# A change to a kernel

A Trainium2 kernel in raw Bass. Each change is traced through the code before it is run; then its result is given, and at the end why.

## The inputs

From the reference program:

~~~python
D_MODEL = 2048
BATCH = 1
SEQ = 1024
DEPTH = 1
DEC_BATCH = 1
DEC_SEQ = 64
PAST_LEN = 256
CHUNK = 64
E_POOL = 1024
N_POOL_GROUPS = 4
POOL_GROUP = E_POOL // N_POOL_GROUPS
POOL_WINDOWS = (2, 4, 8, 16)
POOL_BUF = max(POOL_WINDOWS) - 1
E_CONV = 1024
CONV_WIDTH = 3
CONV_BUF = CONV_WIDTH - 1
SPLIT_SIZES = (E_POOL, E_POOL, E_CONV, E_CONV, E_CONV, E_CONV, D_MODEL, D_MODEL)
IN_COLS = sum(SPLIT_SIZES)
SPLIT_IDX = tuple(int(i) for i in np.cumsum(SPLIT_SIZES)[:-1])
EPS = 1e-6
kernel_name = 'hybrid_pool_shortconv_gated_stream_step'
_drawn_inputs = setup_inputs
def setup_inputs(seed: int = 0) -> dict:
    key = jax.random.key(seed)
    ks = jax.random.split(key, 14)
    f32 = jnp.float32
    return {
        'x_prompt': jax.random.normal(ks[0], (BATCH, SEQ, D_MODEL), f32),
        'x_sample': jax.random.normal(ks[1], (DEC_BATCH, DEC_SEQ, D_MODEL), f32),
        'state_pool': jax.random.normal(ks[2], (DEPTH, DEC_BATCH, POOL_BUF, E_POOL), f32),
        'state_conv': jax.random.normal(ks[3], (DEPTH, DEC_BATCH, CONV_BUF, E_CONV), f32),
        'norm_g': 1.0 + 0.02 * jax.random.normal(ks[4], (DEPTH, D_MODEL), f32),
        'w_in': jax.random.normal(ks[5], (DEPTH, D_MODEL, IN_COLS), f32) * D_MODEL ** -0.5,
        'b_gate': 0.02 * jax.random.normal(ks[6], (DEPTH, 2 * D_MODEL), f32),
        'w_pool_mix': jax.random.normal(ks[7], (DEPTH, N_POOL_GROUPS, POOL_GROUP, POOL_GROUP), f32) * POOL_GROUP ** -0.5,
        'pool_scale': 1.0 + 0.02 * jax.random.normal(ks[8], (DEPTH, E_POOL), f32),
        'w_conv': jax.random.normal(ks[9], (DEPTH, CONV_WIDTH, E_CONV), f32) * CONV_WIDTH ** -0.5,
        'w_proj_pool': jax.random.normal(ks[10], (DEPTH, E_POOL, D_MODEL), f32) * E_POOL ** -0.5,
        'w_proj_conv': jax.random.normal(ks[11], (DEPTH, E_CONV, D_MODEL), f32) * E_CONV ** -0.5,
        'w_out': jax.random.normal(ks[12], (DEPTH, D_MODEL, D_MODEL), f32) * D_MODEL ** -0.5,
        'final_norm_g': 1.0 + 0.02 * jax.random.normal(ks[13], (D_MODEL,), f32),
    }
def setup_inputs(seed=0):
    import zlib
    import numpy as np
    out = dict(_drawn_inputs(seed))
    spreads = {}
    factors = {}
    for name, (base, spread) in spreads.items():
        noise = np.random.default_rng([zlib.crc32(name.encode()), seed]).standard_normal(out[name].shape)
        drawn = base * np.exp(spread * noise) if base else spread * noise
        out[name] = __import__('jax').numpy.asarray(drawn.astype(out[name].dtype))
    for name, factor in factors.items():
        out[name] = (out[name] * factor).astype(out[name].dtype)
    return out
~~~

## The kernel

This version passes the check below. Parts that the changes do not touch are left out, as marked.

~~~python
from contextlib import ExitStack
import concourse.bass as bass
from concourse import mybir
F32 = mybir.dt.float32
F32R = mybir.dt.float32r
ALU = mybir.AluOpType
ACT = mybir.ActivationFunctionType
P = 128
EPS = 1e-6
WINDOWS = (2, 4, 8, 16)
def bass_hybrid_stream_step(nc, x_prompt, x_sample, state_pool, state_conv, norm_g, w_in, b_gate,
                            w_pool_mix, pool_scale, w_conv, w_proj_pool, w_proj_conv, w_out,
                            final_norm_g, y_prompt, y_sample, new_pool_prompt, new_conv_prompt,
                            new_pool_sample, new_conv_sample):
    _, SEQ, D = x_prompt.shape
    DEC = x_sample.shape[1]
    E = w_proj_pool.shape[1]
# ... lines 18 to 20 left out
    GROUP = w_pool_mix.shape[2]
    HALO = POOL_BUF + CONV_BUF
    TOK = SEQ + DEC
    TH = TOK // 2
    HC = TH // 2
    A = 6 * P
    AH = A // 2
    B = TOK - A
    TT = -(-TOK // P)
# ... lines 30 to 33 left out
    KQ = 4
    NG = E // GROUP
    R = 4
    assert KD == 4 * KQ and KE == 2 * KQ and NG == len(WINDOWS) and GROUP == 2 * P
    assert TH % 4 == 0 and TOK % P == DEC == BT * P - B
    NQ = 7
    TARGET = ((0, 0), (1, 1), (0, 1), (0, 1), (1, 1), (0, 0), (1, 0))
    XA, ZA, V, BG, CG, ZB, GA = (k * NG for k in range(7))
    GB = GA + 2 * NG
    ORDER, KIND = [], []
    for i in range(NG):
        ORDER += [XA + i, GA + 2 * i, ZA + i, GA + 2 * i + 1]
        KIND += ["xa", "gate", "za", "gate"]
    for i in range(NG):
        ORDER += [V + i, CG + i, BG + i, ZB + i]
        KIND += ["v", "cg", "bg", "zb"]
    ORDER += [GB + i for i in range(2 * NG)]
    KIND += ["gate"] * (2 * NG)
    NIN = len(ORDER)
    NOUT = D // (2 * P)
    H0, H1, YA, YB, M0, M1 = range(6)
    SIZES = (NIN, NIN, NOUT, NOUT, NOUT, NOUT)
    FIRST = [sum(SIZES[:ph]) for ph in range(7)]
    NP = FIRST[6]
    NS = NQ * NP
    CONV0 = 4 * NG
    GB0 = 8 * NG
    NB = D // P
    def phase(g):
        return max(ph for ph in range(6) if FIRST[ph] <= g)
    def is_partial(g):
        return phase(g) in (H1, M1)
# ... lines 66 to 76 left out
    def ring(g):
        ph = phase(g)
        if ph in (H0, H1):
            return (g - (ph == H1)) % 3
        return (g - FIRST[ph] + (ph in (YA, YB, M1))) % 2
    def position(g):
        ph = phase(g)
        return (g - FIRST[ph] + (ph in (H0, M0))) % SIZES[ph]
    def is_kept(g):
        return g + 1 in (FIRST[H1], FIRST[M1])
    stored_after, n_stored = {}, [0, 0, 0]
    for g in range(FIRST[M1]):
        ph, j = phase(g), position(g)
        if ph == H1:
            k = {"gate": 1, "za": 2, "zb": 2}.get(KIND[j], 0)
        else:
            k = 0 if is_kept(g) else {H0: 1, YA: 1, YB: 3, M0: 1}[ph]
        n_stored[ring(g)] += 16 * k
        stored_after[g] = n_stored[ring(g)]
    with ExitStack() as ctx:
# ... lines 97 to 100 left out
        OPS_B = NQ * KQ * 2 * TH * 4
        PB_B = 2 * TOK * 4
        XE_N = POOL_BUF + SEQ + POOL_BUF + DEC
        U_N = CONV_BUF + SEQ + CONV_BUF + DEC
        XE_B = -(-2 * XE_N * 4 // 32) * 32
        DS_B = 2 * 2 * HC * 4
        PB0 = OPS_B
        XE0 = PB0 + 3 * PB_B
        WS0 = XE0 + XE_B
        DS0 = WS0 + XE_B
        MIX0 = DS0 + DS_B
        ARENA = DS0 + PB_B
# ... lines 113 to 115 left out
        def at(name, offset, shape, dt=F32):
            n = 4
            for k in shape:
                n *= k
            assert offset + n <= ARENA, name
            return nc.alloc_sbuf_tensor_at(name, [P, *shape], dt, offset=base + offset)
        ops = at("ops", 0, [NQ, KQ, 2, TH], F32R)
        ops_raw = [at(f"ops_raw{q}", q * KQ * 2 * TH * 4, [KQ, 2, TH]) for q in range(NQ)]
        pb = [at(f"pb{k}", PB0 + k * PB_B, [2, TOK]) for k in range(3)]
        xe = at("xe", XE0, [2, XE_N])
        ws = at("ws", WS0, [2, XE_N])
        za_sig = at("za_sig", WS0, [2, TOK])
        ds = at("ds", DS0, [2, 2, HC], F32R)
        mix_raw = at("mix_raw", DS0, [2, GROUP])
        mix_hi = at("mix_hi", MIX0, [2, GROUP], F32R)
        mix_lo = at("mix_lo", MIX0 + 2 * GROUP * 4, [2, GROUP], F32R)
        u = at("u", XE0, [2, U_N])
        zb_sig = at("zb_sig", XE0, [2, TOK])
        cv = at("cv", WS0, [2, U_N - CONV_BUF])
        gate = [at(f"gate{c}", PB0 + 2 * PB_B + c * TOK * 4, [TOK]) for c in range(2)]
        ma = [at(f"ma{c}", DS0 + c * TOK * 4, [TOK]) for c in range(2)]
# ... lines 137 to 145 stand in the diff
        vec_rows = at("vec_rows", TT * D * 4 + KE * TOK * 4 + D * 4, [P])
        state_rows = at("state_rows", TT * D * 4 + KE * TOK * 4 + D * 4 + P * 4, [E])
        h0raw = at("h0raw", PB0, [KE, TOK])
        t4 = at("t4", PB0 + KE * TOK * 4, [KQ, TH])
        junk = at("junk", DS0, [D])
        pb_first = at("pb_first", DS0, [2, TOK])
        OPM_B = NQ * KQ * 2 * AH * 4
        opm = at("opm", 0, [NQ, KQ, 2, AH], F32R)
        opm_raw = [at(f"opm_raw{q}", q * KQ * 2 * AH * 4, [KQ, 2, AH]) for q in range(NQ)]
        opb = at("opb", OPM_B, [KD, 2, B], F32R)
        opb_raw = [at(f"opb_raw{c}", OPM_B + c * KQ * 2 * B * 4, [KQ, 2, B]) for c in range(KQ)]
        assert OPM_B + KD * 2 * B * 4 <= PB0 + PB_B
        pbm = [at(f"pbm{k}", (XE0, PB0 + PB_B)[k], [2, A]) for k in range(2)]
        xcol = [at(f"xcol{k}", (PB0 + 2 * PB_B, DS0)[k], [AT, 2 * P]) for k in range(2)]
        sqj = at("sqj", DS0 + AT * 2 * P * 4, [2 * P])
        res = at("res", 0, [BT, D])
        assert BT * D * 4 <= 2 * KQ * 2 * AH * 4
        ob = at("ob", BT * D * 4, [2, B])
        fin = [at(f"fin{k}", BT * D * 4 + 2 * B * 4 + k * D * 4, [D]) for k in range(2)]
        fin_g = at("fin_g", WS0, [D])
# ... lines 166 to 175 left out
        ratio = tile("ratio", [NG, POOL_BUF])
        ssq = tile("ssq", [TT])
        var = tile("var", [TT])
        rstd = tile("rstd", [TT])
        power = tile("power", [TT])
        sums_a = tile("sums_a", [AT, NOUT])
        sums_b = tile("sums_b", [BT, NB])
        part = nc.dram_tensor("part", (NIN, P, 2 * TOK), F32, kind="Internal").ap()
        part_m = nc.dram_tensor("part_m", (NOUT, P, 2 * A), F32, kind="Internal").ap()
        gates = nc.dram_tensor("gates", (4 * NG, P, 2, TOK), F32, kind="Internal").ap()
        part_a = nc.dram_tensor("part_a", (NOUT, P, 2, TOK), F32, kind="Internal").ap()
        opq = {ph: nc.dram_tensor(f"opq{ph}", (P, 8, KQ, TH if ph < M0 else AH), F32, kind="Internal").ap()
               for ph in (H1, YA, YB, M0, M1)}
# ... lines 189 to 192 left out
        def bank(s):
# ... lines 194 to 196 left out
            if phase(g) < M0:
                return k, (0, 1), HC
            return (1, (0,), AH) if q in (1, 3) else (0, (k,), AH)
# ... lines 200 to 202 left out
        def out_tile(g):
            return pb_first if g == 0 else pbm[ring(g)] if g >= FIRST[M0] else pb[ring(g)]
        def target(s):
            g, q = divmod(s, NQ)
            c, th = TARGET[q]
            _, banks, n = bank(s)
            w = n * len(banks)
            return out_tile(g)[:, c, th * w:(th + 1) * w].rearrange("p (b n) -> p b n", n=n)
        def operand(ph):
            return (ops, ops_raw) if ph < M0 else (opm, opm_raw)
# ... lines 213 to 228 left out
        x_landed = [sem(f"x_landed{t}") for t in range(TT)]
        row_squared = sem("row_squared")
# ... lines 231 to 243 left out
        product_done = sem("product_done")
# ... lines 245 to 247 left out
        ops_lo = sem("ops_lo")
        ops_landed = [sem(f"ops_landed{k}") for k in range(NQ)]
        tb_landed = sem("tb_landed")
        tb_made = sem("tb_made")
        tb_stored = sem("tb_stored")
        pb_landed = [sem(f"pb_landed{k}") for k in range(3)]
        pb_stored = [sem(f"pb_stored{k}") for k in range(3)]
# ... lines 255 to 279 left out
        merged = sem("merged")
# ... lines 281 to 305 left out
        def weights_of(g, h):
            ph, j = phase(g), position(g)
            w, k0, c = {H0: lambda: (w_in, 0, ORDER[j]), H1: lambda: (w_in, E, ORDER[j]),
                        YA: lambda: (w_proj_pool, 0, j), YB: lambda: (w_proj_conv, 0, j),
                        M0: lambda: (w_out, 0, j), M1: lambda: (w_out, E, j)}[ph]()
# ... lines 311 to 328 left out
        NW = NS + 4 * NB
        def split_of(t, n):
            return t[:, n % R, :].rearrange("p (kt c) -> p kt c", c=P)
        def x_rows(t):
            return x_prompt[0, t * P:(t + 1) * P, :] if t < SEQ // P else x_sample[0]
        def y_rows(t):
            return y_prompt[0, t * P:(t + 1) * P, :] if t < SEQ // P else y_sample[0]
        def rows(t):
            return P if t < SEQ // P else DEC
        block = ctx.enter_context(nc.Block())
        SUMS = [(NQ * (FIRST[H0] + 4 + k) + 3, H1, k) for k in range(KQ)]
        SUMS += [(NQ * (FIRST[H1] + 4 * (k + 1)), YA, k) for k in range(KQ)]
        SUMS += [(NQ * (FIRST[H1] + CONV0 + 4 * (k + 1)) + 4, YB, k) for k in range(KQ)]
        SUMS += [(NQ * (FIRST[YB] + k + 1) + 1, (M0, M1)[k // KQ], k % KQ) for k in range(NOUT)]
        SUMS_AT = {s: e for e, (s, _, _) in enumerate(SUMS)}
# ... lines 344 to 350 stand in the diff
        h1_half = h1raw[:, :, :].rearrange("p (kt h) n -> p h kt n", h=2)
        B11, B12 = h0_half[:, 0, :, 0:TH], h0_half[:, 0, :, TH:TOK]
        B21, B22 = h0_half[:, 1, :, 0:TH], h0_half[:, 1, :, TH:TOK]
        T1, T2, T3, T4 = ops_raw[1][:, :, 1, :], ops_raw[2][:, :, 1, :], B12, t4[:, :, :]
        FIRST_SUMS = ((T1, B12, B11), (T2, B22, T1), (T4, B21, T2), (T3, B22, B12))
        FIRST_SOURCE = (B11, T1, T2, B22, T3, B21, T4)
        MADE = {1: 1, 2: 2, 6: 3, 4: 4}
        TURNED_0 = -(-TH // P)
        SETUP, SHARED = 4, 6
        stored_before = {}
        seen = [0, 0, 0]
        for g in range(FIRST[M1]):
            stored_before[g] = seen[ring(g)]
            seen[ring(g)] = stored_after[g]
        landed_after, n_landed = {}, [0, 0, 0]
        for g in range(NP):
            if is_partial(g) and not is_kept(g - 1):
                n_landed[ring(g)] += 16
                landed_after[g] = n_landed[ring(g)]
        def where(kind, i):
            return FIRST[H1] + [j for j in range(NIN) if KIND[j] == kind][i]
# ... lines 372 to 383 left out
        def _(sp):
            def load_weights(m):
                if m >= 2 * NP + 2 * NB:
                    return
                if m >= 3:
# ... lines 389 to 391 left out
                    elif h == 0:
# ... lines 393 to 397 left out
                else:
                    cb, kh = divmod(m - 2 * NP, 2)
                    src = w_out[0, kh * E:(kh + 1) * E, cb * P:(cb + 1) * P].rearrange("(kt p) c -> p kt c", p=P)
                    sp.dma_start(raw[:, m % 3, :].rearrange("p (kt c) -> p kt c", c=P), src) \
                        .then_inc(raw_landed[m % 3], 16)
            def load_partial(g):
                ph, j = phase(g), position(g)
                if ph == H1:
                    before = g - 3
                    kind, i = (KIND[j - 3], (j - 3 - CONV0) // 4) if j >= 3 else (None, 0)
                    if j < 3:
                        sp.wait_ge(pb_stored[ring(g)], stored_after[g - 4])
                    elif kind == "xa":
                        sp.wait_ge(dve_drained, dve_count[NQ * before + 6])
                    elif kind in ("v", "cg"):
                        sp.wait_ge(u_made, 2 * i + 2)
                    elif kind == "bg":
                        sp.wait_ge(q_made, 2 * i + 2)
                    else:
                        sp.wait_ge(pb_stored[ring(g)], stored_after[before])
                    sp.wait_ge(pb_stored[ring(j - 1)], stored_after[j - 1])
                    sp.dma_start(pb[ring(g)][:, :, :].rearrange("p c t -> p (c t)"), part[j]) \
                        .then_inc(pb_landed[ring(g)], 16)
                else:
                    if j == 1:
                        sp.wait_ge(pb_stored[ring(g)], stored_after[g - 3])
                    else:
                        sp.wait_ge(turned_back, 2 * (j - 2) + 2)
                    own = FIRST[M0] + j - 1
                    sp.wait_ge(pb_stored[ring(own)], stored_after[own])
# ... lines 428 to 458 stand in the diff
                if kt == 0:
                    sp.wait_ge(h1_stored, 64)
                    sp.wait_ge(ops_lo, NQ)
                else:
                    sp.wait_ge(tb_made, 4 * kt)
                sp.dma_start(tb_in[:, :, :], opq[H1][:, 0:4, kt, :]).then_inc(tb_landed, 16)
            def load_gate(k, c):
                i = 2 * k + c
                if i < 2:
                    sp.wait_ge(pb_stored[2], stored_before_gates)
                else:
                    sp.wait_ge(gated, i - 1)
                w = FIRST[H1] + ORDER.index(GA + k)
                sp.wait_ge(pb_stored[ring(w)], stored_after[w])
                sp.dma_start(gate[c][:, :], gates[k, :, c, :]).then_inc(gate_landed[c], 16)
            stored_before_gates = max(stored_after[g] for g in range(FIRST[YA]) if ring(g) == 2)
            def load_first_branch(j, c):
                i = 2 * j + c
                if i < 2:
                    sp.wait_ge(states_stored, 64)
                else:
                    sp.wait_ge(merged, i - 1)
                w = FIRST[YA] + j
                sp.wait_ge(pb_stored[ring(w)], stored_after[w])
                sp.dma_start(ma[c][:, :], part_a[j, :, c, :]).then_inc(ma_landed[c], 16)
            def load_mix(i):
# ... lines 485 to 498 stand in the diff
                src = x_prompt[0, 0:A, j * 2 * P:(j + 1) * 2 * P].rearrange("(t p) c -> p t c", p=P)
                sp.dma_start(xcol[k][:, :, :], src).then_inc(xcol_landed[k], 16)
            def load_last_tokens(c):
                if c == 0:
                    for k in range(2):
                        sp.wait_ge(pb_stored[k], stored_before[FIRST[M0] + k])
# ... lines 505 to 511 stand in the diff
                sp.wait_ge(product_done, NS - NQ + 2)
                for t in range(BT):
                    sp.dma_start(res[0:rows(AT + t), t, :], x_rows(AT + t)).then_inc(res_landed, 16)
            def load_final(t):
                if t < 2:
                    for k in range(2):
                        sp.wait_ge(spilled[k], 16 * (NOUT // 2))
                else:
                    sp.wait_ge(fin_stored[t % 2], 16 * (t // 2))
                sp.dma_start(fin[t % 2][:, :], spill[t * P:(t + 1) * P, :]).then_inc(fin_landed[t % 2], 16)
            for t in range(1, TT, 2):
                sp.dma_start(xn[0:rows(t), t, :], x_rows(t)).then_inc(x_landed[t], 16)
                if t == 1:
                    for r, src in ((V_B, b_gate[0].rearrange("(r c) -> r c", c=P)),
                                   (V_S, pool_scale[0].rearrange("(r c) -> r c", c=P)),
                                   (V_W, w_conv[0].rearrange("w (r c) -> (w r) c", c=P))):
                        sp.dma_start(vec_rows[r:r + src.shape[0], :], src).then_inc(rows_landed, 16)
# ... lines 529 to 532 left out
                        load_weights(m)
            for s in range(NS):
                g, q = divmod(s, NQ)
                ph, j = phase(g), g - FIRST[phase(g)]
                if q == 0:
                    load_weights(2 * g + 3)
                    if ph == M1:
                        load_x_columns(j)
                    if ph == H1 and j < CONV0 and j % 4 == 1:
                        load_mix(j // 4)
                    if g + 1 < NP and is_partial(g + 1) and not is_kept(g):
                        load_partial(g + 1)
                if ph in (YA, YB) and q < 2:
                    load_gate((ph - YA) * NOUT + j, q)
                    if ph == YB:
                        load_first_branch(j, q)
# ... lines 549 to 560 stand in the diff
                    load_last_tokens(j)
                if ph == M1 and q == 2 and j == KQ:
                    load_final_g()
                if s == NS - NQ + 4:
                    load_last_rows()
            for cb in range(NB):
                load_weights(2 * NP + 2 * cb + 3)
                load_weights(2 * NP + 2 * cb + 4)
                if cb == 1:
                    load_final(0)
                    load_final(1)
                if cb >= 4 and cb % 2 == 0 and cb // 2 < AT:
                    load_final(cb // 2)
            for k, t in enumerate(range(0, BT, 2)):
                sp.wait_ge(y_made_dve, k + 1)
                sp.dma_start(y_rows(AT + t), res[0:rows(AT + t), t, :]).then_inc(y_stored, 16)
            sp.wait_ge(y_stored, 16 * BT)
        @block.gpsimd
        def _(pool):
# ... lines 580 to 588 left out
            for i, w in enumerate(WINDOWS):
# ... lines 590 to 592 left out
            for t in range(TT):
# ... lines 594 to 597 left out
            for i in (0, 2, 1, 3):
                kq, th = divmod(i, 2)
                wait_second_copied(pool, TT if th == 1 else TURNED_0)
                pool.dma_start(opq[H1][:, i, :, :], h1_half[:, kq, :, th * TH:(th + 1) * TH]).then_inc(h1_stored, 16)
            def store_sums(e):
                _, ph, kt = SUMS[e]
                pool.wait_ge(tb_made, 4 * e + 4)
                pool.dma_start(opq[ph][:, 4:8, kt, :], ts[ph][:, :, :]).then_inc(tb_stored, 16)
            def store_blocks(g, ph, kt):
                n = TH if ph < M0 else AH
                own = pb[ring(g)]
                pool.dma_start(opq[ph][:, 0, kt, :], own[:, 0, 0:n]).then_inc(pb_stored[ring(g)], 16)
                store_sums([(p, k) for _, p, k in SUMS].index((ph, kt)))
                pool.dma_start(opq[ph][:, 2:4, kt, :], own[:, 1, 0:2 * n].rearrange("p (b n) -> p b n", n=n)) \
                    .then_inc(pb_stored[ring(g)], 16)
# ... lines 613 to 616 left out
            def store_pair(g):
                ph, j, k = phase(g), position(g), ring(g)
                if is_kept(g):
                    return
                if ph == H0:
                    whole_pair(g)
                    pool.dma_start(part[j], out_tile(g)[:, :, :].rearrange("p c t -> p (c t)")).then_inc(pb_stored[k], 16)
                if ph == H1 and KIND[j] == "gate":
                    i = ORDER[j] - GA
                    pool.wait_ge(gate_made, 2 * [x for x in range(NIN) if KIND[x] == "gate"].index(j) + 2)
                    pool.dma_start(gates[i], pb[k][:, :, :]).then_inc(pb_stored[k], 16)
                if ph == H1 and KIND[j] == "za":
                    i = ORDER[j] - ZA
                    pool.wait_ge(ya_made, 4 * i + 4)
                    store_blocks(g, YA, i)
                if ph == H1 and KIND[j] == "zb":
                    i = ORDER[j] - ZB
                    pool.wait_ge(yb_made, 2 * i + 2)
                    store_blocks(g, YB, i)
                if ph == YA:
                    pool.wait_ge(gated, 2 * j + 2)
                    pool.dma_start(part_a[j], pb[k][:, :, :]).then_inc(pb_stored[k], 16)
                if ph == YB:
                    pool.wait_ge(merged, 2 * j + 2)
                    store_blocks(g, (M0, M1)[j // KQ], j % KQ)
                    pool.dma_start(raw_b[:, 2 * j:2 * j + 2, :], pb[k][:, :, A:TOK]).then_inc(pb_stored[k], 16)
                if ph == M0:
                    whole_pair(g)
                    pool.dma_start(part_m[j], out_tile(g)[:, :, :].rearrange("p c t -> p (c t)")) \
                        .then_inc(pb_stored[k], 16)
                if ph == M1:
# ... lines 648 to 650 left out
            def store_states():
                pool.wait_ge(states_copied, 1)
                r = 0
                for dst in (new_pool_prompt, new_pool_sample, new_conv_prompt, new_conv_sample):
                    n = dst.shape[2]
                    pool.dma_start(dst[0, 0], so[r:r + n, :]).then_inc(states_stored, 16)
                    r += n
            for s in range(NS):
                g, q = divmod(s, NQ)
                ph, j = phase(g), g - FIRST[phase(g)]
                if q == 0 and g > 0:
                    if not (phase(g - 1) == H1 and KIND[g - 1 - FIRST[H1]] in ("za", "zb")):
# ... lines 663 to 665 left out
                    if ph == YA and j == 1:
# ... lines 667 to 669 left out
                if s - 2 in SUMS_AT and ph == H0:
# ... lines 671 to 678 left out
            nc.gpsimd.tensor_tensor(rstd[:, AT:TT], var[:, AT:TT], power[:, AT:TT], ALU.pow).then_inc(norm_step, 1)
# ... lines 680 to 683 left out
        def _(pe):
            def product(s):
# ... lines 686 to 689 left out
                if j == 0:
                    pe.wait_ge(ops_lo, NQ * ph + q + 1)
                if s == 0:
                    pe.wait_ge(h0_copied, TT)
                    wait_second_copied(pe, TT)
                elif q == 0 and g > 0:
                    wait_product_drained(pe, s - 2)
                elif q == 1 and g > 0:
                    wait_product_drained(pe, s - 2 if g == FIRST[M0] else s - 5)
                elif q == 5 and g > 0:
                    wait_product_drained(pe, s - 6)
                elif q in (2, 3, 4, 6):
                    wait_product_drained(pe, s - 2)
                fresh = q in (0, 1, 5)
                t, _ = operand(ph)
# ... lines 705 to 712 left out
                mm.then_inc(product_done, 1)
# ... lines 714 to 740 left out
            def turn_states():
                pe.wait_ge(pool_tails, 2 * NG)
                pe.wait_ge(conv_tails, 2 * NG)
                pe.wait_ge(ya_made, 4 * NG)
# ... lines 745 to 747 left out
            def turn_back(j, c):
                pe.wait_ge(dve_drained, dve_count[NQ * (FIRST[M1] + j) + 5 + c])
                if j > 0:
                    pe.wait_ge(summed, 2 * j - 1 + c)
                for t in range(AT):
                    mm = nc.tensor.transpose(flat[2 + c][:, t * P:(t + 1) * P], out_tile(FIRST[M1] + j)[:, c, t * P:(t + 1) * P],
                                             ident[:, :])
                mm.then_inc(turned_back, 1)
            def turn_last(cb):
                pe.wait_ge(ob_made, cb + 1)
                pe.wait_ge(summed, 2 * NOUT)
# ... lines 759 to 766 left out
            for t in range(TT):
# ... lines 768 to 777 left out
            for s in range(NS):
# ... lines 779 to 782 left out
                if ph == YA and j == 1 and q == 0:
                    turn_states()
                if ph == M1 and j > 0 and q in (1, 2):
                    turn_back(j - 1, q - 1)
                product(s)
            for n in range(NS, NW):
                cb, kq = divmod(n - NS, 4)
                if cb == 0 and kq in (1, 2):
                    turn_back(NOUT - 1, kq - 1)
# ... lines 792 to 807 left out
                mm.then_inc(product_done, 1)
            turn_last(NB - 1)
        @block.scalar
        def _(act):
            def split_hi(n):
                if n >= NW:
                    return
                is_sum, k, src = prep_source(n)
                if n >= R:
                    act.wait_ge(product_done, n - R + 1)
                if is_sum:
                    act.wait_ge(s_made, k)
                else:
                    act.wait_ge(raw_landed[k % 3], 16 * (k // 3 + 1))
                nc.scalar.activation(split_of(hi, n), src, ACT.Copy).then_inc(w_hi, 1)
            def drain(s):
                g, q = divmod(s, NQ)
                if s not in act_count:
# ... lines 826 to 832 stand in the diff
                        act.wait_ge(ops_lo, NQ)
                act.wait_ge(product_done, s + 1)
                nc.scalar.copy(target(s), psum(s)).then_inc(act_drained, 1)
# ... lines 836 to 843 stand in the diff
                    act.wait_ge(x_turned, 2 * TURNED_0)
                    act.wait_ge(h0_copied, TURNED_0)
                if o == 3:
                    act.wait_ge(h0_copied, TT)
                if o == 4:
                    act.wait_ge(h1_stored, 64)
                if o in MADE:
                    act.wait_ge(t_made, MADE[o])
                nc.scalar.copy(ops[:, o, :, 0, :], FIRST_SOURCE[o]).then_inc(ops_hi, 1)
            def sigmoid(g, c, dst, bias, done):
                act.wait_ge(dve_drained, dve_count[NQ * g + 5 + c])
                src = pb[ring(g)][:, c, :]
                if bias is None:
                    nc.scalar.activation(dst, src, ACT.Sigmoid).then_inc(done, 1)
                else:
                    nc.scalar.activation(dst, src, ACT.Sigmoid, bias=bias).then_inc(done, 1)
            def input_post(j, q):
                before = j - 1
                for g, c in ((j, 0),) if q == 6 else ((before, 1),) if q == 0 and j > 0 else ():
                    if KIND[g] == "gate":
                        i = 2 * (ORDER[g] - GA) + c
                        sigmoid(FIRST[H1] + g, c, pb[ring(FIRST[H1] + g)][:, c, :], per_channel(V_B + i), gate_made)
                    if KIND[g] == "za":
                        act.wait_ge(diff_made, 2 * (g // 4) + 2)
                        sigmoid(FIRST[H1] + g, c, za_sig[:, c, :], None, za_sigmoid)
                    if KIND[g] == "zb":
                        act.wait_ge(conv_step, 6 * ((g - CONV0) // 4) + 6)
                        sigmoid(FIRST[H1] + g, c, zb_sig[:, c, :], None, zb_sigmoid)
                i, r = divmod(j, 4)
                if j < CONV0:
                    if r == 0 and q == 1:
# ... lines 875 to 881 stand in the diff
                    if r == 1 and q == 0:
                        act.wait_ge(dve_drained, dve_count[NQ * (FIRST[H1] + j - 1) + 6])
                        for k, c in enumerate((SEQ, POOL_BUF + SEQ + DEC)):
                            nc.scalar.copy(tails[:, 2 * i:2 * i + 2, k * POOL_BUF:(k + 1) * POOL_BUF],
                                           xe[:, :, c:c + POOL_BUF]).then_inc(pool_tails, 1)
                    if r == 2 and q == 1:
                        act.wait_ge(mix_landed, 16 * i + 16)
                        if i > 0:
                            act.wait_ge(mix_done, 4 * i)
                        nc.scalar.copy(mix_hi[:, :, :], mix_raw[:, :, :]).then_inc(mix_w_hi, 1)
                    if r == 3 and 2 <= q <= 5:
                        k = q - 2
                        act.wait_ge(diff_made, 2 * i + 2)
                        act.wait_ge(mix_w_lo, i + 1)
                        if 4 * i + k > 0:
# ... lines 897 to 900 left out
                elif j < GB0:
                    i, r = divmod(j - CONV0, 4)
                    if r == 1 and q == 3:
                        if i == 0:
                            act.wait_ge(ds_lo, 4 * NG)
# ... lines 906 to 910 left out
                    if r == 2 and q == 3:
                        act.wait_ge(u_made, 2 * i + 2)
                        for k, c in enumerate((SEQ, CONV_BUF + SEQ + DEC)):
# ... lines 914 to 923 left out
            def square_last(cb):
                act.wait_ge(b_summed, cb + 1)
                act.wait_ge(const_set, 5)
                for t in range(BT):
# ... lines 928 to 930 left out
                    else:
                        act.wait_ge(squared, AT * NOUT)
                    nc.scalar.activation(sqj[0:r, 0:P], res[0:r, t, cb * P:(cb + 1) * P], ACT.Square,
                                         accum_out=sums_b[0:r, t, cb:cb + 1]).then_inc(b_squared, 1)
            for t in range(0, TT, 2):
# ... lines 936 to 938 left out
            def copy_turned(t):
                r = rows(t)
                act.wait_ge(x_turned, 2 * t + 1)
                src = flat[2 * t % 4].rearrange("p (k n) -> p k n", n=P)[:, :, 0:r]
                nc.scalar.copy(h0raw[:, :, t * P:t * P + r], src).then_inc(h0_copied, 1)
                if t >= SHARED:
                    act.wait_ge(x_turned, 2 * t + 2)
                    src = flat[(2 * t + 1) % 4].rearrange("p (k n) -> p k n", n=P)[:, :, 0:r]
                    nc.scalar.copy(h1raw[:, :, t * P:t * P + r], src).then_inc(h1_shared, 1)
            for t in range(TT):
                r = rows(t)
                act.wait_ge(x_landed[t], 16)
                if t > 0:
                    act.wait_ge(row_squared, t)
                nc.scalar.activation(junk[0:r, :], xn[0:r, t, :], ACT.Square, accum_out=ssq[0:r, t:t + 1]) \
                    .then_inc(row_squared, 1)
                if t > 1:
                    copy_turned(t - 2)
            copy_turned(TT - 2)
            first_operand_hi(0)
            split_hi(0)
            copy_turned(TT - 1)
            split_hi(1)
            split_hi(2)
            for s in range(NS):
# ... lines 964 to 972 left out
                if ph == YA and j == 0 and q == 0:
                    input_post(NIN, 0)
                if ph == YA and j == 1 and q == 2:
                    act.wait_ge(states_turned, 1)
                    nc.scalar.copy(so[0:2 * HALO, :], flat[3][0:2 * HALO, 0:E]).then_inc(states_copied, 1)
                if ph == M1 and j > 0 and q >= 4:
                    square_columns(j - 1, range(2 * (q - 4), 2 * (q - 3)))
                if ph == M1 and 2 <= j < 2 + KQ and q == 1:
# ... lines 981 to 986 left out
            for n in range(NS, NW):
                cb, kq = divmod(n - NS, 4)
                split_hi(n + R - 1)
                if kq == 0 and cb > 0:
                    act.wait_ge(product_done, n)
# ... lines 992 to 994 left out
                if cb == 0 and kq == 3:
                    square_columns(NOUT - 1)
                if cb > 0 and kq == 3:
                    square_last(cb - 1)
            act.wait_ge(product_done, NW)
# ... lines 1000 to 1010 left out
        def _(dve):
            def split_lo(n):
                if n >= NW:
                    return
                _, _, src = prep_source(n)
                dve.wait_ge(w_hi, n + 1)
                nc.vector.tensor_tensor(split_of(lo, n), src, f32(split_of(hi, n)), ALU.subtract).then_inc(w_lo, 1)
            def weight_sum(n):
# ... lines 1019 to 1026 left out
                elif q == 2:
                    dve.wait_ge(s_made, 4 * g + 1)
                    a, b, op = sb_of(g, 1), raw_block(g, 0, 0), ALU.subtract
                elif q == 3:
# ... lines 1031 to 1035 left out
            def drain(s):
# ... lines 1037 to 1040 left out
                if is_partial(g):
# ... lines 1042 to 1044 left out
                    elif q == 0:
                        dve.wait_ge(pb_landed[ring(g)], landed_after[g])
                    if q in (3, 4, 5):
                        dve.wait_ge(dve_drained, dve_count[NQ * g + (2, 1, 0)[q - 3]])
                else:
                    dve.wait_ge(act_drained, act_count[NQ * g + (2, 1, 0)[q - 3]])
                dve.wait_ge(product_done, s + 1)
                if phase(g) == H1 and KIND[g - FIRST[H1]] == "xa" and q >= 3:
                    b, _, _ = bank(s)
                    src = pb[ring(g)]
                    for k, b0, n in ((0, 0, HC), (1, 0, HC)) if th == 0 else \
                            ((0, 0, HC), (1, 0, SEQ - TH - HC), (1, SEQ - TH - HC, DEC)):
                        tok = th * TH + k * HC + b0
                        e0 = tok + POOL_BUF + (POOL_BUF if tok >= SEQ else 0)
                        each = nc.vector.tensor_tensor(xe[:, c, e0:e0 + n], ps[b][:, k, b0:b0 + n],
                                                       src[:, c, tok:tok + n], ALU.add)
                    each.then_inc(dve_drained, 1)
                else:
                    nc.vector.tensor_tensor(target(s), target(s), psum(s), ALU.add).then_inc(dve_drained, 1)
# ... lines 1064 to 1070 stand in the diff
                if k == 0:
                    dve.wait_ge(h0_copied, TT)
                    dve.wait_ge(x_turned, 2 * TT)
                if k in (1, 2):
                    dve.wait_ge(t_made, k)
                nc.vector.tensor_tensor(dst, one, other, ALU.subtract).then_inc(t_made, 1)
            def first_operand_lo(o):
                dve.wait_ge(ops_hi, o + 1)
                if o in (1, 2):
                    dve.wait_ge(t_made, o + 1)
                nc.vector.tensor_tensor(ops[:, o, :, 1, :], FIRST_SOURCE[o], f32(ops[:, o, :, 0, :]), ALU.subtract) \
                    .then_inc(ops_lo, 1)
            def block_sums(e, steps):
                _, ph, kt = SUMS[e]
                n, dst = TH if ph < M0 else AH, ts[ph]
                if ph == H1:
                    src = [tb_in[:, i, :] for i in range(4)]
                else:
                    own = pb[ring(where("za" if ph == YA else "zb", kt) if ph < M0 else FIRST[YB] + (ph - M0) * KQ + kt)]
                    src = [own[:, i // 2, i % 2 * n:(i % 2 + 1) * n] for i in range(4)]
                if 0 in steps:
                    if e > 0:
                        dve.wait_ge(tb_stored, 16 * e)
                    if ph == H1:
                        dve.wait_ge(tb_landed, 16 * kt + 16)
                    if ph == YA:
                        dve.wait_ge(ya_made, 4 * kt + 4)
                    if ph == YB:
# ... lines 1099 to 1105 stand in the diff
                                                     (dst[:, 3, :], src[2], dst[:, 1, :]))):
                    if k not in steps:
                        continue
                    if k == 2:
                        dve.wait_ge(tb_made, 4 * e + 1)
                    if k == 3:
                        dve.wait_ge(tb_made, 4 * e + 3)
                    nc.vector.tensor_tensor(d, one, other, ALU.subtract).then_inc(tb_made, 1)
            steps = [0]
            def window(i, k):
                w = WINDOWS[i]
                c, k = divmod(k, i + 2)
                if c == 0 and k == 0:
                    dve.wait_ge(halo_set, 2 * i + 2)
                    dve.wait_ge(dve_drained, dve_count[NQ * (FIRST[H1] + 4 * i) + 6])
                    if i > 0:
# ... lines 1122 to 1128 stand in the diff
                src = xe[:, c, :] if k == 0 else ws[:, (k - 1) % 2, :]
                if k > 0:
                    dve.wait_ge(window_step, steps[0])
                if k <= i:
                    nc.vector.tensor_tensor(ws[:, k % 2, 2 * n - 1:XE_N], src[:, 2 * n - 1:XE_N],
                                            src[:, n - 1:XE_N - n], ALU.add).then_inc(window_step, 1)
                    steps[0] += 1
                else:
                    head = src[:, POOL_BUF:2 * POOL_BUF]
                    nc.vector.tensor_tensor(head, head, ratio[:, i, :], ALU.mult).then_inc(window_step, 1)
                    steps[0] += 1
                    dve.wait_ge(window_step, steps[0])
                    dve.wait_ge(pool_tails, 2 * i + 2)
                    own = xe[:, c, POOL_BUF:XE_N]
                    nc.vector.scalar_tensor_tensor(own, src[:, POOL_BUF:XE_N], 1.0 / w, own, ALU.mult, ALU.subtract) \
                        .then_inc(diff_made, 1)
            def gate_za(i, c):
                own = pb[ring(where("za", i))][:, c, :]
# ... lines 1147 to 1155 left out
            def mixed(i, k):
                own = pb[ring(where("za", i))][:, :, k * HC:(k + 1) * HC]
# ... lines 1158 to 1160 left out
            def conv_input(i, c):
                a, b = pb[ring(where("v", i))], pb[ring(where("cg", i))]
                dve.wait_ge(u_halo, 2 * i + 2)
                dve.wait_ge(dve_drained, dve_count[NQ * where("cg", i) + 5 + c])
# ... lines 1165 to 1178 left out
            def conv_gate(i, c):
                own = pb[ring(where("bg", i))]
                dve.wait_ge(conv_step, TAPS * (2 * i + c) + TAPS)
                dve.wait_ge(dve_drained, dve_count[NQ * where("bg", i) + 5 + c])
# ... lines 1183 to 1186 left out
            def gate_zb(i, c):
                own = pb[ring(where("zb", i))][:, c, :]
                dve.wait_ge(zb_sigmoid, 2 * i + c + 1)
                nc.vector.tensor_tensor(own, own, zb_sig[:, c, :], ALU.mult).then_inc(zb_gated, 1)
            def conv_out(i, c):
                own = pb[ring(where("zb", i))]
# ... lines 1193 to 1227 left out
            def merge(g, c):
                ph, j = phase(g), g - FIRST[phase(g)]
                own = pb[ring(g)][:, c, :]
                k = 2 * ((ph - YA) * NOUT + j) + c
# ... lines 1232 to 1238 left out
                if ph == YB:
                    dve.wait_ge(gated, k + 1)
                    dve.wait_ge(ma_landed[c], 16 * (j + 1))
                    nc.vector.tensor_tensor(own, own, ma[c][:, :], ALU.add).then_inc(merged, 1)
# ... lines 1243 to 1248 left out
            def sum_last(cb):
# ... lines 1250 to 1253 left out
                src = flat[2 + cb % 2]
                own = res[:, 0:BT - 1, cols]
                nc.vector.tensor_tensor(own, own, src[:, 0:(BT - 1) * P].rearrange("p (t n) -> p t n", n=P), ALU.add)
                own = res[0:DEC, BT - 1, cols]
                nc.vector.tensor_tensor(own, own, src[0:DEC, (BT - 1) * P:BT * P], ALU.add).then_inc(b_summed, 1)
# ... lines 1259 to 1268 left out
            def copy_second(t):
                r = rows(t)
                dve.wait_ge(x_turned, 2 * t + 2)
                src = flat[(2 * t + 1) % 4].rearrange("p (k n) -> p k n", n=P)[:, :, 0:r]
                nc.vector.tensor_copy(h1raw[:, :, t * P:t * P + r], src).then_inc(h1_copied, 1)
            def variance(t):
                r = rows(t)
                dve.wait_ge(row_squared, t + 1)
# ... lines 1277 to 1280 left out
            for t in range(TT):
                r = rows(t)
                if t + 1 < TT:
# ... lines 1284 to 1303 left out
            for s in range(NS):
# ... lines 1305 to 1320 left out
                if ph in (YA, YB) and q == 6:
                    merge(g, 0)
                if q == 0 and g > 0 and phase(g - 1) in (YA, YB):
                    merge(g - 1, 1)
                if ph == M1 and j > 0 and q in (2, 3):
                    sum_columns(j - 1, q - 2)
                if ph == M1 and 2 <= j < 2 + KQ and q == 5:
# ... lines 1328 to 1335 left out
            for n in range(NS, NW):
                cb, kq = divmod(n - NS, 4)
                split_lo(n + R - 1)
                if cb == 0 and kq in (1, 2):
                    sum_columns(NOUT - 1, kq - 1)
                if cb == 1 and kq == 0:
                    dve.wait_ge(squared, AT * NOUT)
# ... lines 1343 to 1362 left out
            nc.vector.reduce_sum(ssq[:, AT:TT], sums_b[:, :, :], mybir.AxisListType.X).then_inc(norm_step, 1)
            dve.wait_ge(norm_step, 4)
            nc.vector.tensor_scalar(var[:, AT:TT], ssq[:, AT:TT], 1.0 / D, EPS, ALU.mult, ALU.add) \
# ... lines 1366 to 1375 left out
def kernel(**inputs):
# ... lines 1377 to 1386 left out
    depth, _, pool_buf, e_pool = inputs['state_pool'].shape
# ... lines 1388 to 1391 left out
    for i, shape in enumerate(outs):
# ... lines 1393 to 1396 left out
~~~

## The check

Each version is built for the chip and then run in the instruction-level simulator with its race detector on. The run must end, and the outputs must be finite and agree with the reference within bounds. A version can fail by a data race, a semaphore race, a deadlock, NaN or inf, wrong values, a read of memory that it has not written, or a refusal by the build. The simulator fills memory that was never written with NaN and refuses most reads of bytes that still belong to an earlier tile. The race detector takes semaphore waits and drains, with what follows from them, as order. Queue order serves between TensorE's matmuls and transposes, except in the row-tile case below; on another engine it does not order a compute instruction's write after an earlier compute instruction's read, whatever the distance. It also counts as data races, when nothing orders them, two engines on one PSUM bank and 32-partition quadrant, reads included; two matmuls from different row tiles of one tiling mode into one bank and quadrant; and two Pool instructions in which different Q7 cores both read or both write the same 16 partitions, the cores being counted from each operand's start partition. A wait on an engine's compute instruction covers its earlier compute instructions. Most reads of SBUF or PSUM bytes last written under another tensor's name are refused, padding included.

## Change 1, to the kernel above

~~~diff
--- before.py
+++ after.py
@@ -137,9 +137,9 @@
         so = at("so", DS0, [E])
         tb_in = at("tb_in", XE0, [4, TH])
         ts = {ph: at(f"ts{ph}", WS0, [4, TH if ph < M0 else AH]) for ph in (H1, YA, YB, M0, M1)}
-        waiting = {ph: [at(f"waiting{ph}_{k}", place, [KQ, TH if ph < M0 else AH]) for k, place in enumerate(places)]
-                   for ph, places in ((H1, (XE0, WS0)), (YA, (XE0, WS0)), (YB, (XE0, WS0)), (M0, (XE0,)),
-                                      (M1, (WS0, DS0)))}
+        waiting = {ph: {o: at(f"waiting{ph}_{o}", place, [KQ, TH if ph < M0 else AH]) for o, place in places.items()}
+                   for ph, places in ((H1, {5: DS0, 6: WS0}), (YA, {5: XE0, 6: WS0}), (YB, {5: XE0, 6: WS0}),
+                                      (M0, {}), (M1, {5: WS0, 6: DS0}))}
         xn = at("xn", 0, [TT, D])
         h1raw = at("h1raw", TT * D * 4, [KE, TOK])
         gbc = at("gbc", TT * D * 4 + KE * TOK * 4, [D])
@@ -344,7 +344,9 @@
         SUMMED = {ph: sum(p <= ph for _, p, _ in SUMS) for ph in range(6)}
         SOURCE = (0, 4, 5, 3, 6, 2, 7)
         def rounded_at(ph, o):
-            return NQ * (FIRST[ph] - 1) + o + (1 if o < len(waiting[ph]) else 4)
+            return NQ * (FIRST[ph] - 1) + o + 4
+        def in_place_of(ph, o):
+            return o if ph != M0 else (KQ * 2 * AH * (o + 1) - 1) // (KQ * 2 * TH)
         ROUNDED = {rounded_at(ph, o): (ph, o) for ph in range(H1, 6) for o in range(NQ)}
         SPLIT = {rounded_at(ph, o) + 1: (ph, o) for ph in range(H1, 6) for o in range(NQ)}
         h0_half = h0raw[:, :, :].rearrange("p (kt h) n -> p h kt n", h=2)
@@ -428,31 +430,31 @@
                     sp.dma_start(pbm[ring(g)][:, :, :].rearrange("p c t -> p (c t)"), part_m[j]) \
                         .then_inc(pb_landed[ring(g)], 16)
             def load_operand(ph, o):
-                if o < len(waiting[ph]):
-                    if o == 0:
+                if o in waiting[ph]:
+                    if o == min(waiting[ph]):
                         sp.wait_ge(tb_stored, 16 * SUMMED[ph])
+                        for i in range(KQ):
+                            w = where("za", i) if ph == YA else where("zb", i) if ph == YB else \
+                                FIRST[YB] + (ph - M0) * KQ + i
+                            if ph > H1:
+                                sp.wait_ge(pb_stored[ring(w)], stored_after[w])
+                    if ph == H1 and o == 5:
+                        sp.wait_ge(pb_stored[ring(0)], stored_after[0])
                     if ph == YA:
-                        for i in range(NG if o == 0 else 0):
-                            w = where("za", i)
-                            sp.wait_ge(pb_stored[ring(w)], stored_after[w])
                         sp.wait_ge(yb_made, 2 * NG)
                         sp.wait_ge(tb_stored, 16 * SUMMED[YB])
                     if ph == YB:
-                        for i in range(NG if o == 0 else 0):
-                            w = where("zb", i)
+                        sp.wait_ge(ops_lo, NQ * YA + o + 1)
+                    if ph == M1 and o == 6:
+                        sp.wait_ge(merged, 2 * NOUT)
+                    dst = waiting[ph][o][:, :, :]
+                else:
+                    if ph == M0 and o == 0:
+                        sp.wait_ge(tb_stored, 16 * SUMMED[ph])
+                        for i in range(KQ):
+                            w = FIRST[YB] + i
                             sp.wait_ge(pb_stored[ring(w)], stored_after[w])
-                        sp.wait_ge(ops_lo, NQ * YA + o + 1)
-                    if ph in (M0, M1):
-                        for i in range(KQ if o == 0 else 0):
-                            w = FIRST[YB] + (ph - M0) * KQ + i
-                            sp.wait_ge(pb_stored[ring(w)], stored_after[w])
-                        if ph == M0:
-                            sp.wait_ge(ops_lo, NQ * YB + 1)
-                        if o == 1:
-                            sp.wait_ge(merged, 2 * NOUT)
-                    dst = waiting[ph][o][:, :, :]
-                else:
-                    sp.wait_ge(product_done, NQ * (FIRST[ph] - 1) + o + 1)
+                    sp.wait_ge(product_done, NQ * (FIRST[ph] - 1) + in_place_of(ph, o) + 1)
                     dst = operand(ph)[1][o][:, :, 1, :]
                 sp.dma_start(dst, opq[ph][:, SOURCE[o], :, :]).then_inc(ops_landed[o], 16)
             def load_blocks(kt):
@@ -485,14 +487,15 @@
                 if i > 0:
                     sp.wait_ge(mix_done, 4 * i)
                 else:
-                    sp.wait_ge(row_squared, TT)
+                    sp.wait_ge(ops_lo, NQ * H1 + NQ)
                 sp.dma_start(mix_raw[:, :, :], w_pool_mix[0, i].rearrange("(kt p) d -> p kt d", p=P)) \
                     .then_inc(mix_landed, 16)
             def load_x_columns(j):
                 k = j % 2
                 if j < 2:
                     sp.wait_ge(gated, 4 * NOUT)
-                    sp.wait_ge(ops_lo, NQ * M1 + 2)
+                    if j == 1:
+                        sp.wait_ge(ops_lo, NQ * M1 + NQ)
                 else:
                     sp.wait_ge(spilled[k], 16 * (j // 2))
                     sp.wait_ge(squared, AT * (j - 1))
@@ -505,7 +508,7 @@
                 sp.dma_start(opb_raw[c][:, :, 1, :], raw_b[:, c * KQ:(c + 1) * KQ, :]) \
                     .then_inc(opb_landed[c], 16)
             def load_final_g():
-                sp.wait_ge(ops_lo, NQ * M1 + 2)
+                sp.wait_ge(ops_lo, NQ * M1 + NQ)
                 sp.dma_start(fin_g[:, :], final_norm_g.rearrange("(a d) -> a d", a=1).broadcast_to([P, D])) \
                     .then_inc(fin_g_landed, 16)
             def load_last_rows():
@@ -549,12 +552,12 @@
                 if q == 4:
                     load_weights(2 * g + 4)
                 if ph < M1 and g + 2 == FIRST[ph + 1] and q == 5:
-                    for o in range(len(waiting[ph + 1])):
+                    for o in waiting[ph + 1]:
                         load_operand(ph + 1, o)
-                if ph < M1 and g + 1 == FIRST[ph + 1] and q > len(waiting[ph + 1]):
-                    load_operand(ph + 1, q - 1)
-                if H0 < ph and j == 0 and q == 0:
-                    load_operand(ph, NQ - 1)
+                if ph < M1 and g + 1 == FIRST[ph + 1]:
+                    for o in range(NQ):
+                        if o not in waiting[ph + 1] and in_place_of(ph + 1, o) == q - 1:
+                            load_operand(ph + 1, o)
                 if ph == H0 and 4 <= g < 4 + KQ and q == 0:
                     load_blocks(g - 4)
                 if ph == M1 and q == 2 and j < KQ:
@@ -826,7 +829,7 @@
                     return
                 if q == 0:
                     if g == FIRST[M0]:
-                        act.wait_ge(ops_lo, NQ * M0 + 1)
+                        act.wait_ge(ops_lo, NQ * YB + NQ)
                     elif stored_before[g] > 0:
                         act.wait_ge(pb_stored[ring(g)], stored_before[g])
                     if 0 < g < 3:
@@ -836,8 +839,8 @@
             def operand_hi(ph, o):
                 t, t_raw = operand(ph)
                 act.wait_ge(ops_landed[o], 16 * ph)
-                act.wait_ge(product_done, NQ * (FIRST[ph] - 1) + o + 1)
-                src = waiting[ph][o][:, :, :] if o < len(waiting[ph]) else t_raw[o][:, :, 1, :]
+                act.wait_ge(product_done, NQ * (FIRST[ph] - 1) + in_place_of(ph, o) + 1)
+                src = waiting[ph][o][:, :, :] if o in waiting[ph] else t_raw[o][:, :, 1, :]
                 nc.scalar.copy(t[:, o, :, 0, :], src).then_inc(ops_hi, 1)
             def first_operand_hi(o):
                 if o == 0:
@@ -875,7 +878,7 @@
                         if i > 0:
                             act.wait_ge(ds_lo, 4 * i)
                         else:
-                            act.wait_ge(ops_lo, NQ * H1 + 1)
+                            act.wait_ge(tb_made, 4 * KQ)
                         nc.scalar.copy(xe[:, :, 0:POOL_BUF], zero[:, :, :]).then_inc(halo_set, 1)
                         nc.scalar.copy(xe[:, :, POOL_BUF + SEQ:2 * POOL_BUF + SEQ],
                                        state[:, 2 * i:2 * i + 2, 0:POOL_BUF]).then_inc(halo_set, 1)
@@ -1064,7 +1067,7 @@
             def operand_lo(ph, o):
                 t, t_raw = operand(ph)
                 dve.wait_ge(ops_hi, NQ * ph + o + 1)
-                src = waiting[ph][o][:, :, :] if o < len(waiting[ph]) else t_raw[o][:, :, 1, :]
+                src = waiting[ph][o][:, :, :] if o in waiting[ph] else t_raw[o][:, :, 1, :]
                 nc.vector.tensor_tensor(t[:, o, :, 1, :], src, f32(t[:, o, :, 0, :]), ALU.subtract).then_inc(ops_lo, 1)
             def first_operand_sum(k):
                 dst, one, other = FIRST_SUMS[k]
@@ -1099,7 +1102,7 @@
                         dve.wait_ge(yb_made, 2 * kt + 2)
                     if ph in (M0, M1):
                         dve.wait_ge(merged, 2 * ((ph - M0) * KQ + kt) + 2)
-                        dve.wait_ge(ops_lo, NQ * YB + 2)
+                        dve.wait_ge(ops_lo, NQ * YB + NQ)
                 for k, (d, one, other) in enumerate(((dst[:, 0, :], src[1], src[0]),
                                                      (dst[:, 2, :], src[3], src[1]),
                                                      (dst[:, 1, :], src[3], dst[:, 0, :]),
@@ -1122,7 +1125,7 @@
                         dve.wait_ge(za_gated, 2 * i)
                         dve.wait_ge(tb_stored, 16 * (SUMMED[H1] + i))
                     else:
-                        dve.wait_ge(ops_lo, NQ * H1 + 2)
+                        dve.wait_ge(ops_lo, NQ * H1 + NQ)
                 if c == 1 and k == 0:
                     dve.wait_ge(diff_made, 2 * i + 1)
                 n = 1 << k
~~~

### Trace

1. The hunks in order.
- `waiting` becomes a dict keyed by operand: H1 {5: DS0, 6: WS0}, YA and YB {5: XE0, 6: WS0}, M0 none, M1 {5: WS0, 6: DS0}.
- `rounded_at` is always `+ 4`; `in_place_of` is new.
- `load_operand` gets new waits (`tb_stored`, `pb_stored`, `ops_lo`, `merged`, `product_done`).
- `load_mix`, `load_x_columns` and `load_final_g` get new `ops_lo` values.
- The sync loop issues loads differently.
- ACT: the `drain` wait at FIRST[M0], `operand_hi`, and the xe halo wait (now `tb_made`).
- DVE: `operand_lo`, the `block_sums` wait for M0/M1, and the first `window` wait.

2. Numbers. TOK=1088, TH=544, A=768, AH=384; NIN=40, NOUT=8; FIRST = 0, 40, 80, 88, 96, 104, 112. OPS_B=121856=PB0, XE0=147968, WS0=156928, DS0=165888, ARENA=174592. A waiting tile takes 4·544·4=8704 bytes: XE0 ends at 156672, WS0 at 165632, DS0 at 174592, which equals ARENA, so `offset + n <= ARENA` holds. M1 tiles take 6144. Names `waiting{ph}_{o}` are distinct.

3. Is each operand loaded exactly once? For H1, YA, YB and M1, `for o in waiting[ph + 1]` issues 5 then 6 at group FIRST-2, q=5, and q=1..5 of the last group issue o=0..4. For M0, `in_place_of` gives 3071//4352=0, 6143//4352=1, 9215//4352=2, 12287//4352=2, 15359//4352=3, 18431//4352=4, 21503//4352=4. Thus q=1: 0; q=2: 1; q=3: 2,3; q=4: 4; q=5: 5,6. All seven appear, so `ops_landed[o]` reaches 16·ph in every phase. `min(waiting[ph])` is reached only inside `if o in waiting[ph]`, so the empty dict is safe.

4. Does an M0 load overwrite a YB slot still being read? opm[o] ends in ops slot `in_place_of`, and the load waits `NQ * (FIRST[ph] - 1) + in_place_of(ph, o) + 1`. For o=6: bytes 73728 to 86016, slot 4 being 69632 to 87040, wait on product q=4 of group 95. The Trainium skill's TensorE page states that matmuls complete in program order, so this covers slots 0 to 4. Slots 5 and 6 lie beyond. `operand_hi` carries the same wait. Closed.

5. Rounding order. `rounded_at` = 7·(FIRST-1)+o+4, so for H1 o=0 is at 277 (group 39, q=4) and o=6 at 283 (group 40, q=3), with splits one later. `ops_lo` therefore rises in order o. Product 280 needs `ops_lo` 8, split at 278; product 286 needs 14, split at 284. The load of o=0 needs only product 273. No cycle, and keys are distinct. The dispatch lines of ROUNDED and SPLIT are left out.

6. H1 loads, at group 38 q=5. WS0 held ts[H1]; `tb_stored` 64 covers its last read. DS0 held `pb_first`, the out tile of group 0; is its store finished? `if ph == H1 and o == 5` waits `pb_stored[ring(0)]` for stored_after[0]=16, after the only DMA that reads it. A later ring-0 store cannot supply that value early, since group 3's drain waits `stored_before` = 16. The older `junk` writes are ACT's, ahead of its later increments. DRAM contents: blocks 0 to 3 of opq[H1] are covered by `h1_stored` 64, which sync met in `load_blocks(0)`, and blocks 4 to 7 by `tb_stored` 64. The in-place loads follow on the same sequencer. Closed.

7. XE0 in H1. It now keeps tb_in until xe is written. The ACT halo waits `tb_made` 16, after every sum read of tb_in. DVE also writes xe in the drains of group 40 from q=3; what orders these after its own earlier reads? For q 3, 4, 5 the printed wait is on `dve_drained`, a later DVE instruction, covering the sums of groups 4 to 7. For q=6, `product_done` follows PE's `wait_product_drained(pe, s - 2)`. Old h0raw and t4 bytes there were released by `ops_lo` 7, which `load_blocks(0)` waits. Closed.

8. WS0 in H1: `window(0, 0)` waits `ops_lo` 14, an increment of its own engine. Could it be queued before split o=6? It also waits the group-40 drain q=6, step 286, while the split is at 284. The window must already stand behind 286, so no self-wait. 14 covers waiting H1_6 for both readers, ACT through `ops_hi`.

9. DS0 in H1: `load_mix(0)` runs at group 41 q=0 and waits `ops_lo` 14. Does that stop sync before something split 284 needs? Group 41's partial was requested at group 40, and load 85 is requested before load_mix in the same step. Weights up to group 41 come from 83. Partial 42 is needed only later. mix_hi, mix_lo and ds follow `mix_landed`, so they too lie after waiting H1_5. Closed.

10. YA, at group 78: XE0 and WS0 last held conv data and ts[YB]; `yb_made` 8 and `tb_stored` 192 cover these. The za stores are waited at o=5, before every in-place read. YB at group 86: o=5 waits `ops_lo` 20 and o=6 waits 21, exactly the splits of YA_5 and YA_6, reached in group 80. zb stores are waited at o=5.

11. M0 sums write ts at WS0; `ops_lo` NQ*YB+NQ = 28 is reached at step 620 (group 88, q=4), while the first M0 sum is set for 7·89+1=624. No self-deadlock, and YB_6 is covered. M0 data: o=0 waits `tb_stored` 256 and the stores of groups 88 to 91 before any M0 load. `pbm[0]` sits in XE0; ACT's first drain of group 96 waits 28, covering YB_5. M0 no longer has a waiting operand in XE0, so the old 29 is not needed.

12. M1, at group 102: o=5 at WS0 waits `tb_stored` 320, after the last ts[M1] store, and the stores of groups 92 to 95. o=6 at DS0 waits `merged` 16, after the last `ma` read. In place, o=0..4 wait products of group 103.

13. `load_x_columns(0)` drops its `ops_lo` wait. xcol[0] spans 139264 to 145408, last held by pb[2] and the gates, so `gated` 32 suffices. xcol[1] at DS0 waits 42, split at step 732 (group 104, q=4), against a load at group 105 q=0; partial 105 was requested at group 104, so no cycle. sqj starts at 172032, where the M1_6 tile ends, so they do not overlap. `load_final_g` at WS0 waits 42, covering M1_5.

14. Wider chain: at group 87 q=1 the gate load stands before the operand load and waits `gated` 14, the merge of group 86 in step q=0 of group 87. That needs no phase-YB operand. Closed.

15. Weighing. No fault survives in the printed lines. The riskiest new access is the H1 operand 5 load into DS0 while `pb_first` may still be being stored; `sp.wait_ge(pb_stored[ring(0)], stored_after[0])` closes it, with `load_mix`'s wait on 14 on the far side. The remaining doubt is in unprinted dispatch lines. The forecast is that the version passes.

Verdict before the run: it passes the check (chance of passing: 88 in 100).

### Result

The version passed the check. It also gave the right result on a Trainium2 chip.

## Why change 1 passed

A near version deadlocked:

~~~text
DeadlockException: Deadlock detected!
simulate(): machine quiescent with 30 timeline(s) still parked — deadlock:
  core 0 I-1493: parked on SemWait { wait: SyncWait { sync_type: semaphore, id: 144, ant_name: Some("tb_made"), wait_mode: sem_ge_imm, wait_value: Some(80), wait_reg: None }, receive_overhead_ns: 8 }
  core 0 I-19533: parked on SemWait { wait: SyncWait { sync_type: semaphore, id: 132, ant_name: Some("act_drained"), wait_mode: sem_ge_imm, wait_value: Some(225), wait_reg: None }, receive_overhead_ns: 29 }
[cut]
~~~

From that version to this one:

~~~diff
--- before.py
+++ after.py
@@ -829,5 +829,7 @@
                     return
                 if q == 0:
-                    if stored_before[g] > 0:
+                    if g == FIRST[M0]:
+                        act.wait_ge(ops_lo, NQ * YB + NQ)
+                    elif stored_before[g] > 0:
                         act.wait_ge(pb_stored[ring(g)], stored_before[g])
                     if 0 < g < 3:
~~~

The easiest break was the first M0 drain on ACT, step 672 (group 96, q=0), writing `pbm[0]` at XE0. XE0's previous tile is `waiting[YB][5]`. `act.wait_ge(ops_lo, NQ * YB + NQ)` waits for 28, covering its DVE reader, which itself waits `ops_hi`. Split 28 is set for step 620, so the wait looks back.

The near version waited instead on `pb_stored[ring(g)], stored_before[g]`. `ring(96)` is 0 and that sum includes group 95, also ring 0. Group 95's stores go through `store_blocks`, whose `store_sums` waits `tb_made` 4e+4. Group 95 is SUMS entry 19, so 80: the message's first parked wait, likely Pool's. Those sums are set from step 673, after the held drain.

`act_drained` 225 fits that same drain: ACT takes q 0, 1, 2 and 6 of 56 groups before M0, 224 in all. The waiter is likely PE's product 674, through `wait_product_drained(pe, s - 2)`. The lines by which DVE then stalls before its fourth sum are left out, and the message is cut.

The rule is from the code: ACT must not wait at step 672 for stores that depend on later work. `pbm[0]` does not overlap group 95's `pb[0]`, so that wait was unnecessary there.

The trace in hindsight. Step 11 decided it: its 28, reached at step 620, closes the reuse of XE0 by `pbm[0]` at step 672. It judged the wait as cover for YB_5, and did not ask whether a wait on group 95's stores there would close a cycle, which is what the near run shows. Step 15 named the H1 load into DS0 as riskiest; its closing line holds.

The pass settles, for the simulator, the doubt over left-out dispatch lines, on which steps 5, 8, 9, 11 and 13 lean for when splits and sums run. The chip run gave the right result separately.

To carry over. When a drain's output tile moves to another arena region at a phase start, check that its wait names the last reader of that region, and that the awaited stores do not depend on sums scheduled after that drain.
